# A change to a kernel

A Trainium2 kernel in raw Bass. Each change is traced through the code before it is run; then its result is given, and at the end why.

## The inputs

From the reference program:

~~~python
D_MODEL = 1024
BATCH = 1
SEQ = 256
DEPTH = 1
A_HEADS = 4
A_HEAD_DIM = 128
A_WIDTH = A_HEADS * A_HEAD_DIM
A_CHUNK = 128
B_WIDTH = 512
B_KERNEL = 31
C_HEADS = 8
C_NOPE = 64
C_ROPE = 32
C_QK_DIM = C_NOPE + C_ROPE
C_VDIM = 64
C_Q_RANK = 384
C_KV_RANK = 256
Q_BLOCK = 128
ROPE_THETA = 10000.0
N_BRANCHES = 3
N_EXPERTS = 16
EXPERT_FF = 1536
CAPACITY_FACTOR = 2
EPS = 1e-6
IN_SIZES = (
    A_WIDTH,
    A_WIDTH,
    A_WIDTH,
    A_WIDTH,
    4 * A_HEADS,
    2 * B_WIDTH,
    C_Q_RANK,
    C_KV_RANK,
    C_ROPE,
    N_BRANCHES * D_MODEL,
)
IN_WIDTH = int(sum(IN_SIZES))
IN_OFFSETS = tuple(int(o) for o in np.cumsum(IN_SIZES)[:-1])
GDN_HEADS = 4
GDN_DK = 128
GDN_DV = 128
HG_HEADS = 4
HG_DK = 128
HG_DV = 128
GDN_QK = GDN_HEADS * GDN_DK
GDN_V = GDN_HEADS * GDN_DV
HG_K = HG_HEADS * HG_DK
HG_V = HG_HEADS * HG_DV
D_MIX = GDN_V + HG_V
D_IN = 2 * GDN_QK + 2 * GDN_V + 2 * GDN_HEADS + 2 * HG_K + 2 * HG_V
CONV_K = 4
CHUNK = 64
N_EXPERTS_2 = 64
TOP_K = 8
def setup_inputs(seed=0):
    out = dict(first_inputs(seed))
    for name, value in second_inputs(seed + 1).items():
        if name != "x":
            out[name + "_2"] = value
    return out
def setup_inputs(seed=0):
    import zlib
    import numpy as np
    out = dict(_drawn_inputs(seed))
    spreads = {}
    factors = {'conv_ln_b': 8.355,
     'cq_norm_g': 6.627,
     'ckv_norm_g': 3.955,
     'q_norm_g': 7.836,
     'k_norm_g': 4.671,
     'norm1_w_2': 3.488,
     'gdn_norm_w_2': 23.901,
     'hg_lb_2': 4.297,
     'hg_norm_w_2': 21.193,
     'final_norm_w_2': 8.706,
     'a_norm_g': 7.57,
     'conv_b': 5.151,
     'conv_ln_g': 8.0,
     'ffn_norm_g': 5.501,
     'norm2_w_2': 7.29,
     'router_bias_2': 5.324}
    for name, (base, spread) in spreads.items():
        noise = np.random.default_rng([zlib.crc32(name.encode()), seed]).standard_normal(out[name].shape)
        drawn = base * np.exp(spread * noise) if base else spread * noise
        out[name] = __import__('jax').numpy.asarray(drawn.astype(out[name].dtype))
    for name, factor in factors.items():
        out[name] = (out[name] * factor).astype(out[name].dtype)
    return out
~~~

## The kernel

This version passes the check below. Parts that the changes do not touch are left out, as marked.

~~~python
from contextlib import ExitStack
import numpy as np
import concourse.bass as bass
from concourse import mybir
from concourse.alu_op_type import AluOpType as ALU
F32 = mybir.dt.float32
F32R = mybir.dt.float32r
ACT = mybir.ActivationFunctionType
AX = mybir.AxisListType
P = 128
S = 256
TT = S // P
D = 1024
KD = D // P
EPS = 1e-6
PC = 2048
SLOTS = 12
N_MIX1, MIX1_SLOTS = 59, 9
LATER = [(N_MIX1 - 9 + i) % 9 for i in range(5)] + [9, 10, 11] + [(N_MIX1 - 4 + i) % 9 for i in range(4)]
def slot_of(n):
    return n % MIX1_SLOTS if n < N_MIX1 else LATER[(n - N_MIX1) % SLOTS]
def landings(n):
    if n < N_MIX1:
        return n // MIX1_SLOTS + 1
    return sum(1 for i in range(N_MIX1) if i % MIX1_SLOTS == slot_of(n)) + (n - N_MIX1) // SLOTS + 1
# ... lines 26 to 55 left out
N_PIECES = 43 + 24 + 18 * E1 + 21 + 3
# ... lines 57 to 69 left out
def build(nc, x_in, stream_in, experts_in, vec_in, cst_in, finw_in, out, order, e1_groups=E1 // 4):
    ctx = ExitStack()
    with ctx:
# ... lines 73 to 75 left out
        def sem(name):
            if name not in sems:
                sems[name] = ctx.enter_context(nc.semaphore(name))
            return sems[name]
# ... lines 80 to 83 left out
        ring, ring_r = zip(*(twice(f"piece{i}", PC) for i in range(SLOTS)))
# ... lines 85 to 91 left out
        WORK = 16500
        work, work_r = (v.ap() for v in twice("work", WORK))
# ... lines 94 to 101 left out
        def cols(base, at, *dims):
            n = int(np.prod(dims))
            v = base[:, at:at + n]
            if len(dims) == 2:
                v = v.rearrange("p (a b) -> p a b", a=dims[0])
            if len(dims) == 3:
                v = v.rearrange("p (a b c) -> p a b c", a=dims[0], b=dims[1])
            if len(dims) == 4:
                v = v.rearrange("p (a b c d) -> p a b c d", a=dims[0], b=dims[1], c=dims[2])
            return v
# ... lines 112 to 147 left out
        landed = [sem(f"landed{i}") for i in range(SLOTS)]
        piece_used = sem("piece_used")
# ... lines 150 to 155 left out
        w0 = 0
# ... lines 157 to 160 left out
        merged = cols(work, w0, 8, S)
        w0 += 8 * S
        v_ext = cols(work, w0, TT, AH, AD + 1)
        w0 += TT * AH * (AD + 1)
        so_t = cols(work, w0, TT, AH * AD)
        w0 += TT * AH * AD
        gtmp = cols(work, w0 + 1536, 2, 512)
        u_pad = cols(work, w0, 4, S + BK - 1)
        w0 += 4 * (S + BK - 1)
        sig_u = cols(work, w0, 4, S)
        qk_t = cols(work, w0, TT, 2 * CH, CQK)
        prob = [cols(work, w0 + 512 * i, TT, S) for i in range(2)]
# ... lines 173 to 176 left out
        qkT = cols(work, w0, 2 * CH, S)
        qk_sq = cols(work, w0, TT, 2 * CH, CQK)
        junk = work[:, w0:w0 + CQR]
        warg = [work[:, w0 + 768 * i:w0 + 768 * (i + 1)] for i in range(2)]
        h_t = cols(work, w0 + 1536, TT, AH, AD)
        w0 += 2 * CH * S
        rows = {r: work[0:64, w0 + S * i:w0 + S * (i + 1)] for i, r in enumerate((0, 1, 3, 4, 5))}
        rows[2] = rows[0]
        w0 += 5 * S
# ... lines 186 to 191 stand in the diff
        rs_c, ss_c, hss, hrs = small[:, 4:8], small[:, 8:12], small[:, 16:24], small[:, 24:32]
        qkss, qkrs, acol, fcol = small[:, 32:64], small[:, 64:96], small[:, 96:112], small[:, 112:128]
        smax, ssum, den = small[:, 128:144], small[:, 144:160], small[:, 160:162]
        w0 = 0
        onehot = cols(work_r, w0, TT, E1 * CAP)
        weighted = cols(work, w0 + 1024, TT, E1 * CAP)
        backT = cols(work, w0 + 2048, 4, S)
        xg = cols(work, w0 + 3072, KD, E1 * CAP)
        w0 += 3072 + KD * E1 * CAP
        xe = [cols(work, w0 + 256 * i, KD, CAP) for i in range(2)]
# ... lines 202 to 212 left out
        xn_high, xn_low = (cols(work_r, w0 + 76 + TT * D * i, TT, D) for i in range(2))
        assert w0 + 76 + 2 * TT * D <= WORK
# ... lines 215 to 218 left out
        oT2 = cols(flat, 0, KD, S)
        w0 = 0
# ... lines 221 to 234 left out
        grow = [work[0:GH, s0 + 6144 + S * i:s0 + 6144 + S * (i + 1)] for i in range(3)]
        vb, kbe, wT, uu = Ti, Xi[:, 0:4], Xi[:, 4:8], Lm
# ... lines 237 to 242 stand in the diff
        nexpa = small[0:GH, 76:77]
        oss, ors = small[:, 80:90], small[:, 90:100]
        x_high, x_low = (cols(work_r, TT * D * i, TT, D) for i in range(2))
        w0 = 2 * TT * D
        xg2 = [cols(work, w0 + KD * S * i, KD, S) for i in range(2)]
        w0 += 2 * KD * S
        onehot2 = [cols(work_r, w0 + TT * S * i, TT, S) for i in range(2)]
# ... lines 250 to 258 left out
        oneT = [cols(work_r, w0 + S * i, TT, P) for i in range(3)]
        w0 += 3 * S
        posT, gateT = work[0:E2, w0:w0 + S], work[0:E2, w0 + S:w0 + 2 * S]
        y_high, y_low = work_r[:, w0:w0 + D], work_r[:, w0 + D:w0 + 2 * D]
# ... lines 263 to 283 left out
        assert w0 <= WORK, w0
# ... lines 285 to 294 left out
        def _(pe):
            def piece(name):
                n = len(order)
                order.append(name)
                pe.wait_ge(landed[slot_of(n)], 16 * landings(n))
                return ring[slot_of(n)].ap()
            def release(ins, name=None):
                ins.then_inc(piece_used, 1)
                if name:
                    products[name] = (products[name][0], piece_used, len(order))
# ... lines 305 to 317 left out
            def turn(name, blocks, readers=1):
                ps = fill(name, readers)
                for i, (src, n) in enumerate(blocks):
                    m = src.shape[1]
                    last = pe.transpose(ps[0:m, i * n:(i + 1) * n], src, ident[0:n, 0:n])
                complete(last, name)
            def token_major(name, width):
                w = cols(piece(name), 0, KD, S)
                ps = fill(name)
                for t in range(TT):
                    for k in range(KD):
                        last = pe.matmul(ps[:, t * S:t * S + width], xnT[:, k, t * P:(t + 1) * P],
                                         w[:, k, 0:width], start=(k == 0), stop=(k == KD - 1))
                release(last, name)
            def feature_major(name, blocks=2):
                w = cols(piece(name), 0, KD, S)
                ps = fill(name)
                for b in range(blocks):
                    for k in range(KD):
                        last = pe.matmul(ps[:, b * S:(b + 1) * S], w[:, k, b * P:(b + 1) * P],
                                         xnT[:, k, :], start=(k == 0), stop=(k == KD - 1))
                release(last, name)
            def half_of(name, b):
                w = cols(piece(name) if b == 0 else ring[slot_of(order.index(name))].ap(), 0, KD, S)
                ps = fill(name) if b == 0 else held(name)
                for k in range(KD):
                    last = pe.matmul(ps[:, b * S:(b + 1) * S], w[:, k, b * P:(b + 1) * P], xnT[:, k, :],
                                     start=(k == 0), stop=(k == KD - 1))
                if b:
                    release(last, name)
            def turn_x(name, n, meanwhile=None):
# ... lines 349 to 351 left out
                        turn(f"{name}{t}{hk}", [(xn_t[:, t, (4 * hk + i) * P:(4 * hk + i + 1) * P], P)
                                                for i in range(4)])
# ... lines 354 to 369 stand in the diff
            def score(h):
                ps = fill(f"sc{h}")
# ... lines 372 to 388 left out
            def memory(h):
# ... lines 390 to 392 left out
                for d in range(2):
                    ps = fill(f"mem{h}{d}")
                    for t in range(TT):
                        for n, (c, kt) in enumerate(parts[d][t]):
# ... lines 397 to 401 left out
            def modulate():
                q = modulated[0]
                modulated[0] += 1
                for b in range(2):
                    w = cols(piece(f"ada{2 * q + b}"), 0, KD, S)
                    if b == 0:
                        ps = fill(f"ada_parts{q}")
                    for kk in range(2):
                        for j in range(4):
                            k = 4 * kk + j
                            last = pe.matmul(ps[32 * j:32 * (j + 1), b * S:(b + 1) * S],
                                             cact[:, k:k + 1].to_broadcast([P, 32]), w[:, k, :],
                                             start=(kk == 0), stop=(kk == 1))
# ... lines 415 to 425 left out
            w = cols(piece("F0"), 0, KD, S)
            ps = fill("gates_a")
            for half in range(2):
                for k in range(KD):
                    last = pe.matmul(ps[0:64, half * S:(half + 1) * S],
                                     w[:, k, half * 64:half * 64 + 64], xnT[:, k, :],
                                     start=(k == 0), stop=(k == KD - 1))
# ... lines 433 to 438 left out
            for i, n in enumerate((256, 256, 160)):
# ... lines 440 to 512 left out
            for i, r in enumerate((2, 4)):
# ... lines 514 to 539 left out
            for j in range(4):
# ... lines 541 to 544 left out
                for i in range(3):
                    if i != 1:
                        wy = piece(f"y{j}{i}")
                    w = cols(wy, 1024 * (i % 2), 4, S)
                    src = (hT, uc, oT)[i]
                    ps = fill(f"y{j}{i}_")
                    for b in range(2):
                        for k in range(4):
# ... lines 553 to 560 stand in the diff
                for k in range(KD):
                    last = pe.matmul(ps[:, t * E1:(t + 1) * E1], xnT[:, k, t * P:(t + 1) * P],
                                     V("router", k * E1, (k + 1) * E1), start=(k == 0), stop=(k == KD - 1))
# ... lines 564 to 570 left out
            for k in range(KD):
# ... lines 572 to 584 left out
            def piece_in_loop(n, it, rounds):
                pe.wait_ge(landed[slot_of(n)], it * (16 * rounds) + 16 * landings(n))
                return ring[slot_of(n)].ap()
            drain_banks()
            first1 = len(order)
            pe.nop().then_inc(sem("scattered"), 1)
            def gate_up(n, it, e, i):
# ... lines 592 to 595 left out
                for p in range(12):
# ... lines 597 to 599 left out
                    for c in range(4):
                        k, m, t = (4 * p + c) // 6, (4 * p + c) // 3 % 2, (4 * p + c) % 3
                        last = pe.matmul(bank[2 * m + i % 2][CAP * t:CAP * (t + 1), :], xe[i % 2][:, k, :],
                                         w[:, c, :], start=(k == 0), stop=(k == KD - 1))
                    last.then_inc(piece_used, 1)
# ... lines 605 to 612 left out
            def down(n, it, e, j):
                pe.wait_ge(sem("hiddenT_ready"), e + 1)
                for q in range(6):
# ... lines 616 to 623 left out
                    last.then_inc(piece_used, 1)
# ... lines 625 to 669 left out
            def weighted_keys(n):
                if n:
                    pe.wait_ge(sem("level_ready"), n)
                kk, qq = (hk, hq) if n == 0 else (hK, hQ)
# ... lines 674 to 728 left out
            for h in range(GH):
                ps = fill(f"kk{h}")
                q, k = qkv[:, h, :], qkv[:, 4 + h, :]
                for t in range(TT):
                    tile = slice(t * P, (t + 1) * P)
# ... lines 734 to 736 left out
                complete(last, f"kk{h}")
# ... lines 738 to 773 left out
            def per_head(name, terms):
                ps = fill(name)
                for h in range(GH):
                    pairs = terms(h)
                    for n, (l, r) in enumerate(pairs):
# ... lines 779 to 792 left out
            for g in range(4):
                ps = fill(f"gate_rows{g}")
                for i in range(4):
                    j = 32 + 4 * g + i
                    last = pe.matmul(ps[:, i * P:(i + 1) * P], modc[:, j:j + 1].to_broadcast([P, P]), ident,
# ... lines 798 to 809 stand in the diff
                for k in range(KD):
                    last = pe.matmul(ps[:, t * E2:(t + 1) * E2], xnT[:, k, t * P:(t + 1) * P],
                                     V("router2", k * E2, (k + 1) * E2), start=(k == 0), stop=(k == KD - 1))
            complete(last, "router2")
            drain_banks()
            first2 = len(order)
            def next_piece(n):
                pe.wait_ge(landed[slot_of(n)], 16 * landings(n))
                return ring[slot_of(n)].ap()
            order.extend(["sha", "shb", "shd"])
            for part in range(2):
                w = cols(next_piece(first2 + part), 0, 4, 2 * DE)
                for t in range(TT):
                    for kk in range(4):
                        k = 4 * part + kk
                        last = pe.matmul((H_BANK, Y_BANK)[t], xnT[:, k, t * P:(t + 1) * P], w[:, kk, :],
                                         start=(k == 0), stop=(k == KD - 1))
                    if part and t == 0:
                        last.then_inc(sem("shared_up"), 1)
                last.then_inc(piece_used, 1)
# ... lines 830 to 863 left out
            last.then_inc(piece_used, 1)
# ... lines 865 to 875 left out
            def gather(b, q, out_):
                pe.wait_ge(sem("onehot2_ready"), b + 1)
                for kk in range(2):
                    k = 2 * q + kk
                    for t in range(TT):
                        for part in (x_high, x_low):
                            last = pe.matmul(out_[:, kk * S:(kk + 1) * S], part[:, t, k * P:(k + 1) * P],
# ... lines 883 to 890 left out
            def gate_up2(g):
# ... lines 892 to 894 left out
                for part in range(2):
                    w = [cols(next_piece(n), 0, 4, 2 * DE) for n in ups[g][part]]
                    for kk in range(4):
                        k = 4 * part + kk
                        for i in range(len(slots)):
# ... lines 900 to 902 left out
                            if kk == 3:
                                last.then_inc(piece_used, 1)
            def down2(g, half):
                width, slots = GROUPS[g]
                w = [cols(next_piece(n), 0, 2, D) for n in downs[g]]
                for f in range(2):
                    for i in range(len(slots)):
# ... lines 910 to 912 left out
                        if f and half:
                            last.then_inc(piece_used, 1)
# ... lines 915 to 964 left out
        def _(act):
# ... lines 966 to 979 left out
            def read_parts(q):
                act.wait_ge(*full(f"ada_parts{q}"))
                act.activation(ada_parts[:, 512 * (q % 2):512 * (q % 2 + 1)], held(f"ada_parts{q}"),
                               ACT.Copy).then_inc(emptied(f"ada_parts{q}"), 1)
            def read_modulation(n):
                act.wait_ge(*full(f"mod{n}"))
                act.activation(modc[:, 8 * n:8 * n + 8], held(f"mod{n}")[:, 0:8],
                               ACT.Copy).then_inc(emptied(f"mod{n}"), 1)
            def read_gate(i, j):
                act.wait_ge(*full(f"g{j}{i}"))
                act.activation(branch_gate(i, j), held(f"g{j}{i}"), ACT.Copy).then_inc(emptied(f"g{j}{i}"), 1)
# ... lines 991 to 1001 left out
            for i, n in enumerate((256, 256, 160)):
                act.wait_ge(*full(f"lat{i}"))
                act.activation(c_t[:, :, 256 * i:256 * i + n], cols(held(f"lat{i}"), 0, TT, S)[:, :, 0:n],
                               ACT.Copy).then_inc(emptied(f"lat{i}"), 1)
# ... lines 1006 to 1016 left out
            for h in range(AH):
                act.wait_ge(*full(f"F{h + 5}"))
                act.activation(fqk[:, 2 * h:2 * h + 2, :], cols(held(f"F{h + 5}"), 0, 2, S),
                               ACT.Copy).then_inc(emptied(f"F{h + 5}"), 1)
# ... lines 1021 to 1056 left out
            for half in range(2):
                for t in range(TT):
                    act.wait_ge(*full(f"uq{t}{half}"))
                    act.activation(qk_t[:, t, 4 * half:4 * half + 4, :],
                                   cols(held(f"uq{t}{half}"), 0, 4, CQK),
                                   ACT.Copy).then_inc(emptied(f"uq{t}{half}"), 1)
# ... lines 1063 to 1066 left out
            for t in range(TT):
                for half in range(2):
# ... lines 1069 to 1072 left out
                    act.activation(vc_t[:, t, 4 * half:4 * half + 4, :], kv[:, :, CN:CN + CV],
                                   ACT.Copy).then_inc(emptied(f"ukv{t}{half}"), 1)
# ... lines 1075 to 1084 left out
            for g in (0, 2, 1, 3):
                for t in range(TT):
                    act.wait_ge(*full(f"hT{g}{t}"))
                    ins = act.activation(qkT[0:CQK, 4 * g:4 * g + 4, t * P:(t + 1) * P],
                                         cols(held(f"hT{g}{t}"), 0, 4, P)[0:CQK], ACT.Copy)
# ... lines 1090 to 1106 left out
            def read_output(i):
                act.wait_ge(*full(f"o{i}"))
                steps.link(act.activation(oT[:, i, :], held(f"o{i}")[:, 0:S], ACT.Copy))
# ... lines 1110 to 1115 left out
            for h in range(CH):
# ... lines 1117 to 1130 left out
                steps.link(act.activation(probT[h % 2].rearrange("p t s -> p (t s)"), held(f"pT{h}"),
                                          ACT.Copy))
# ... lines 1133 to 1151 left out
            for i in range(3):
                if i:
                    act.wait_ge(*full(f"g3{i}"))
                    act.activation(branch_gate(i, 3), held(f"g3{i}"), ACT.Sigmoid).then_inc(emptied(f"g3{i}"), 1)
                for j in range(3 if i else 4):
# ... lines 1157 to 1162 stand in the diff
            act.activation(aff, aff, ACT.Exp).then_inc(sem("affinity_exp"), 1)
            act.wait_ge(sem("x_normed"), 2)
            act.activation(xn_high, xn_t, ACT.Copy).then_inc(sem("xn_high_ready"), 1)
            for k in range(1, KD, 2):
                act.wait_ge(*full(f"xg{k}"))
                steps.link(act.activation(xg[:, k, :], held(f"xg{k}"), ACT.Copy,
# ... lines 1169 to 1171 left out
            for t in range(TT):
                act.wait_ge(*full(f"backT{t}"))
                steps.link(act.activation(backT[:, :, t * P:(t + 1) * P], cols(held(f"backT{t}"), 0, 4, P),
                                          ACT.Copy))
# ... lines 1176 to 1178 left out
            first1 = order.index("e0gu0")
            act.nop().then_inc(sem("outputs_read"), 1)
            def gate_of(it, j):
                done = first1 + 12 if j == 0 else it * 72 + (first1 + 6 + 18 * j)
                act.wait_ge(piece_used, done)
# ... lines 1184 to 1187 left out
            def outputs_of(it, last_group):
                act.wait_ge(piece_used, it * 72 + (first1 + (72 if last_group else 84)))
                act.wait_ge(sem("scattered"), it * 4 + 1)
                for half in range(2):
                    ins = act.activation(y_now[:, half * 512:(half + 1) * 512], bank[4 + half], ACT.Copy)
# ... lines 1193 to 1202 left out
            def read(name, out_, width=512, func=ACT.Copy, **kw):
                act.wait_ge(*full(name))
                n = out_.shape[0]
                act.activation(out_, held(name)[0:n, 0:width], func, **kw).then_inc(emptied(name), 1)
            def put(name, out_, **kw):
                read(name, out_, **kw)
# ... lines 1209 to 1250 left out
            for i in range(2):
                act.wait_ge(*full(f"U{i}"))
                for t in range(TT):
                    ins = act.activation(iB[:, 4 * t + 2 * i:4 * t + 2 * i + 2, :],
                                         cols(held(f"U{i}"), t * S, 2, P), ACT.Copy)
# ... lines 1256 to 1267 left out
            for n in range(1, 9):
                act.wait_ge(sem("level_args"), n)
                act.activation(hE, hE, ACT.Exp).then_inc(sem("level_exps"), 1)
                if n <= 6:
                    name = f"S{n + 4}"
                    act.wait_ge(*full(name))
                    act.activation(pad2[:, 2 * (n - 1):2 * n, CONV2 - 1:], cols(held(name), 0, 2, S),
                                   ACT.Copy).then_inc(emptied(name), 1)
# ... lines 1276 to 1289 left out
            for h in range(GH):
                act.wait_ge(*full(f"bc{h}"))
                steps.mark(act.activation(egb[:, h, :], held(f"bc{h}")[:, P:2 * P], ACT.Exp))
                steps.mark(act.activation(dec[:, 2 * h:2 * h + 2, :], cols(held(f"bc{h}"), 0, 2, P), ACT.Copy))
                act.activation(attnT[:, 2 * h:2 * h + 2, :], cols(held(f"bc{h}"), S, 2, P),
                               ACT.Copy).then_inc(emptied(f"bc{h}"), 1)
# ... lines 1296 to 1321 left out
            for n in range(1, LEVELS):
                for half in range(2):
                    if n > 1:
                        act.wait_ge(*full(f"XU{n - 1}{half}"))
                    put(f"X{n}{half}", wide(Xi)[:, 512 * half:512 * (half + 1)])
                    act.nop().then_inc(sem("X_ready"), 1)
# ... lines 1328 to 1333 stand in the diff
            put("wT", wide(wT))
            act.wait_ge(*full("oA0"))
            put("state", wide(S1))
# ... lines 1337 to 1341 left out
                                              ACT.Square, accum_out=oss[:, 4 * t + h:4 * t + h + 1]))
            steps.mark(inverse_root(ors[:, 0:8], oss[:, 0:8], P))
            steps.mark(inverse_root(ors[:, 8:10], oss[:, 8:10], HH * P))
# ... lines 1345 to 1354 stand in the diff
            act.preload_act_table_set("sigmoid_and_others")
            act.wait_ge(sem("x_normed"), 4)
            act.activation(x_high, xn_t, ACT.Copy).then_inc(sem("x_high_ready"), 1)
# ... lines 1358 to 1363 left out
            for t in range(TT):
                if t == 0:
                    act.wait_ge(sem("shared_up"), 1)
                else:
                    act.wait_ge(piece_used, first2 + 2)
                act.activation(silu2[t], (H_BANK, Y_BANK)[t][:, 0:DE], ACT.Silu).then_inc(sem("silu2"), 1)
            for t in range(TT):
                act.wait_ge(sem("turned2"), TT)
                act.activation(hid2T[t], cols(T_BANK, t * DE, 2, P), ACT.Copy).then_inc(sem("hiddenT2_ready"), 1)
            act.wait_ge(sem("tabled"), TABLED["slot_gates"])
            act.activation(slot_gate, cols(T_BANK, 0, TT, NS), ACT.Copy).then_inc(sem("slot_gate_ready"), 1)
# ... lines 1375 to 1381 left out
            def gates_of(g):
                act.activation(gate_junk, T_BANK[:, S:2 * S], ACT.Copy,
                               accum_out=place_gate[:, g:g + 1]).then_inc(sem("place_gate_ready"), 1)
            def y_of(g, half):
                act.wait_ge(sem("y_full") if half == 0 else piece_used,
# ... lines 1387 to 1389 left out
                act.activation(y_high[:, half * 512:(half + 1) * 512], Y_BANK,
                               ACT.Copy).then_inc(sem("y_high_ready"), 1)
# ... lines 1392 to 1395 left out
            for g in range(N_GROUPS + 1):
                b, q = g // 2 + 1, 2 * (g % 2)
                if g < N_GROUPS:
                    act.wait_ge(piece_used, first2 + 3 + used_after_up(g))
# ... lines 1400 to 1406 left out
                if g < N_GROUPS:
                    act.wait_ge(sem("turned2"), TT + g + 2)
                    act.activation(hid2T[g % 2], cols(T_BANK, 0, 2, P), ACT.Copy).then_inc(sem("hiddenT2_ready"), 1)
# ... lines 1410 to 1420 left out
        def _(dve):
            steps = Steps(dve, sem("vector_steps"))
# ... lines 1423 to 1554 left out
            for i, o in enumerate((acol, fcol)):
# ... lines 1556 to 1622 left out
            for t in range(TT):
                dve.wait_ge(*full(f"memT{t}"))
                steps.link(tt(hT[:, :, t * P:(t + 1) * P], cols(held(f"memT{t}"), 0, 4, P),
# ... lines 1626 to 1631 stand in the diff
                    dve.wait_ge(sem("branch_gates"), i + 1)
                    dve.wait_ge(*was_emptied(f"g{j}{i}"))
                    mj = merged[:, 2 * j:2 * j + 2, :].rearrange("p b s -> p (b s)")
                    steps.link(tt(mj if i == 0 else gtmp[:, i - 1, :], branch_gate(i, j), held(f"y{j}{i}_"),
                                  ALU.mult))
# ... lines 1637 to 1643 stand in the diff
                    v = x_t[:, t, n * 512:(n + 1) * 512]
                    steps.link(tt(v, v, held(f"wo{t}{n}"), ALU.add))
                    dve.nop().then_inc(emptied(f"wo{t}{n}"), 1)
# ... lines 1647 to 1652 left out
            steps.link(tt(aff, lg, spread(mx1, E1), ALU.subtract))
# ... lines 1654 to 1660 left out
            tt(xn_low, xn_t, xn_high, ALU.subtract).then_inc(sem("xn_low_ready"), 1)
# ... lines 1662 to 1683 left out
            for k in range(0, KD, 2):
# ... lines 1685 to 1688 left out
            first1 = order.index("e0gu0")
# ... lines 1690 to 1695 left out
            def hiddenT_of(it, j):
                dve.wait_ge(sem("hidden_turned"), it * 4 + (j + 1))
                dve.wait_ge(piece_used, it * 72 + (first1 + 12 + 18 * (j - 1)))
# ... lines 1699 to 1718 left out
            def read_modulated(name, weight, shift, scale):
                steps.link(stt(scol1, scale, 1.0, weight, ALU.add, ALU.mult))
                dve.nop().then_inc(sem("scales_ready"), 1)
                for t in range(TT):
                    out_ = xnT[:, 0:4, t * P:(t + 1) * P]
# ... lines 1724 to 1727 left out
                    tt(out_, out_, spread(shift[:, 0:4], P), ALU.add).then_inc(sem("xnT_ready"), 1)
# ... lines 1729 to 1731 left out
            tt(lb, V("lb0"), V("lb1"), ALU.subtract).then_inc(sem("lb_diff"), 1)
# ... lines 1733 to 1831 left out
            for h in range(GH):
                steps.link(dve.tensor_copy(glast[:, h:h + 1], dec[:, 2 * h, P - 1:P]))
                for t in range(TT):
                    v = dec[:, 2 * h + t, :]
                    steps.mark(ts(v, v, gcol[:, 4 * t + h:4 * t + h + 1], 0.0, ALU.subtract, ALU.min))
# ... lines 1837 to 1839 left out
            steps.mark(tt(tcol, glast, gcol[:, 0:4], ALU.subtract))
# ... lines 1841 to 1852 left out
            for h in range(GH):
                dve.wait_ge(*full(f"kk{h}"))
                v = slice(2 * h, 2 * h + 2)
                steps.mark(tt(LT[:, v, :], LT[:, v, :], cols(held(f"kk{h}"), 0, 2, P), ALU.mult))
                steps.mark(tt(attnT[:, v, :], dec[:, v, :], cols(held(f"kk{h}"), S, 2, P), ALU.mult))
                steps.settle()
                dve.nop().then_inc(emptied(f"kk{h}"), 1)
            for h in range(GH):
                dve.wait_ge(*was_emptied(f"bc{h}"))
            for i in range(2):
                h4 = slice(4 * i, 4 * i + 4)
                steps.mark(tt(Lm[:, h4, :], LT[:, h4, :], repeated(C("levels", 0, P), 4), ALU.mult))
            for i in range(2):
                h4 = slice(4 * i, 4 * i + 4)
                steps.settle()
                tt(Ui[:, h4, :], repeated(ident, 4), Lm[:, h4, :], ALU.subtract).then_inc(sem("U_ready"), 1)
            dve.wait_ge(sem("U_ready"), 2)
            for n in range(1, LEVELS):
# ... lines 1871 to 1880 left out
                if n < LEVELS - 1:
                    for i in range(2):
                        h4 = slice(4 * i, 4 * i + 4)
                        dve.wait_ge(*full(f"TX{n}{i}"))
                        tt(Ti[:, h4, :], Ti[:, h4, :], cols(held(f"TX{n}{i}"), 0, 4, P),
                           ALU.subtract).then_inc(emptied(f"TX{n}{i}"), 1)
                for i in range(2):
                    h4 = slice(4 * i, 4 * i + 4)
                    dve.wait_ge(*full(f"XU{n}{i}"))
                    steps.link(tt(Ui[:, h4, :], Ui[:, h4, :], cols(held(f"XU{n}{i}"), 0, 4, P),
                                  ALU.subtract))
# ... lines 1892 to 1894 left out
            steps.link(tt(kbe, k_t[:, 4:8, :], spread(ecol, P), ALU.mult))
            dve.nop().then_inc(sem("vb_ready"), 1)
# ... lines 1897 to 1906 stand in the diff
                steps.mark(tt(a, a, spread(ors[:, 4 * t:4 * t + 4], P), ALU.mult))
                steps.mark(ts(o_t[:, t, 512:1024], o_t[:, t, 512:1024], ors[:, 8 + t:9 + t], None, ALU.mult))
            steps.settle()
            for i in range(4):
# ... lines 1911 to 1924 stand in the diff
            for t in range(TT):
                for n in range(2):
                    dve.wait_ge(*full(f"wp{t}{n}"))
                    v, tmp = x_t[:, t, n * 512:(n + 1) * 512], ytmp[n]
                    steps.link(tt(tmp, held(f"wp{t}{n}"), gmod[:, n * 512:(n + 1) * 512], ALU.mult))
                    dve.nop().then_inc(emptied(f"wp{t}{n}"), 1)
# ... lines 1931 to 1990 left out
            for i, width in enumerate(WIDTHS):
# ... lines 1992 to 1996 left out
                steps.link(tt(keys, keys, taken, ALU.subtract))
                if 8 * (i + 1) in KNOWN:
                    fetch(KNOWN.index(8 * (i + 1)))
# ... lines 2000 to 2012 left out
            def onehot_of(b):
                for g in (2 * b, 2 * b + 1):
                    width, slots = GROUPS[g]
                    n, s0 = len(slots), slots[0]
                    for t in range(TT):
                        out_ = onehot2[b % 2][:, t, P * (g % 2):P * (g % 2 + 1)]
# ... lines 2019 to 2056 left out
            def y_rest_of(g, half):
                dve.wait_ge(sem("y_high_ready"), 2 * g + half + 1)
                c = slice(half * 512, (half + 1) * 512)
                tt(y_low[:, c], Y_BANK, y_high[:, c], ALU.subtract).then_inc(sem("y_low_ready"), 1)
# ... lines 2061 to 2101 left out
        def _(pool):
            pool.wait_ge(sem("xg_read"), KD)
            first1 = order.index("e0gu0")
            def load_tokens(it, j):
                pool.wait_ge(piece_used, it * 72 + max(first1 + 6 + 18 * (j - 2), first1 + 12 if j == 2 else 1))
# ... lines 2107 to 2124 left out
            for n in range(1, LEVELS):
                for i in range(2):
# ... lines 2127 to 2130 left out
                    h4 = slice(4 * i, 4 * i + 4)
                    nc.gpsimd.tensor_tensor(Lm[:, h4, :], LT[:, h4, :],
# ... lines 2133 to 2135 left out
            nc.gpsimd.tensor_tensor(x_low, xn_t, x_high, ALU.subtract).then_inc(sem("x_low_ready"), 1)
        @block.sync
        def _(sp):
            sp.dma_start(x_t, x_in.rearrange("o (t p) d -> p (o t) d", p=P)).then_inc(inputs_landed, 16)
            sp.dma_start(cst, cst_in).then_inc(inputs_landed, 16)
            sp.dma_start(vec, vec_in).then_inc(inputs_landed, 16)
            n_pieces = len(order)
            assert order.index("e0gu0") == N_MIX1
            for n in range(N_MIX1):
                if n >= MIX1_SLOTS:
                    sp.wait_ge(piece_used, n + 1 - MIX1_SLOTS)
                sp.dma_start(ring[slot_of(n)].ap(), stream_in[n]).then_inc(landed[slot_of(n)], 16)
            for m in range(SLOTS):
                if m < 5:
                    sp.wait_ge(piece_used, N_MIX1 - 9 + m + 1)
                elif m < 8:
                    sp.wait_ge(sem("merged_ready"), 4)
                else:
                    sp.wait_ge(piece_used, N_MIX1 - 4 + (m - 8) + 1)
                n = N_MIX1 + m
                sp.dma_start(ring[slot_of(n)].ap(), stream_in[n]).then_inc(landed[slot_of(n)], 16)
            full_rounds = (n_pieces - N_MIX1) // SLOTS
            with sp.Fori(1, full_rounds) as i:
                for m in range(SLOTS):
                    sp.wait_ge(piece_used, i * SLOTS + (N_MIX1 + m + 1 - SLOTS))
                    sp.dma_start(ring[LATER[m]].ap(), stream_in[i * SLOTS + (N_MIX1 + m)]
                                 ).then_inc(landed[LATER[m]], 16)
            for n in range(N_MIX1 + full_rounds * SLOTS, n_pieces):
                sp.wait_ge(piece_used, n + 1 - SLOTS)
                sp.dma_start(ring[slot_of(n)].ap(), stream_in[n]).then_inc(landed[slot_of(n)], 16)
            def expert_piece(n, s, part):
                e = sp.value_load(fetched[0:1, s:s + 1], min_val=0, max_val=2 * E2 - 1)
# ... lines 2168 to 2173 stand in the diff
                if g < N_GROUPS:
                    slots = GROUPS[g][1]
                    while slots[-1] >= ([0] + KNOWN)[stages]:
                        stages += 1
                    sp.wait_ge(sem("owners_known"), stages)
# ... lines 2179 to 2186 left out
            for t in range(TT):
                sp.wait_ge(sem("out_ready"), t + 1)
                sp.dma_start(out[0, t * P:(t + 1) * P], xn_t[:, t, :]).then_inc(sem("stored"), 16)
            sp.wait_ge(sem("stored"), 16 * TT)
def k_major(w):
    return w.reshape(w.shape[0] // P, P, w.shape[1]).transpose(1, 0, 2)
def layout(a):
# ... lines 2194 to 2209 left out
    for j in range(4):
        c = slice(j * P, (j + 1) * P)
        c2 = slice(BW + j * P, BW + (j + 1) * P)
# ... lines 2213 to 2220 left out
    for half in range(2):
# ... lines 2222 to 2231 left out
    for q in range(4):
        pieces[f"wo{q}"] = k_major(a["w_out"][0][S * q:S * (q + 1)]).reshape(P, -1)
        pieces[f"wp{q}"] = k_major(a["w_out_2"][0][S * q:S * (q + 1)]).reshape(P, -1)
    ada = a["w_ada_2"][0]
    for i, kind in enumerate((0, 1, 3, 4, 2, 5)):
# ... lines 2237 to 2313 left out
def make(nc, **kw):
    order = []
# ... lines 2316 to 2332 left out
def kernel(**inputs):
# ... lines 2334 to 2336 left out
    order = make(nc, n_pieces=N_PIECES)
# ... lines 2338 to 2340 left out
~~~

## The check

Each version is built for the chip and then run in the instruction-level simulator with its race detector on. The run must end, and the outputs must be finite and agree with the reference within bounds. A version can fail by a data race, a semaphore race, a deadlock, NaN or inf, wrong values, a read of memory that it has not written, or a refusal by the build. The simulator fills memory that was never written with NaN and refuses most reads of bytes that still belong to an earlier tile.

## Change 1, to the kernel above

~~~diff
--- before.py
+++ after.py
@@ -186,6 +186,10 @@
         assert w0 <= WORK, w0
         def branch_gate(i, j):
             return ring[MIX1_SLOTS + i].ap()[:, 512 * j:512 * (j + 1)]
+        at_parts = 5 * S + 8 * S
+        merged_high, merged_low = (cols(work_r, at_parts + 2048 * i, KD, S) for i in range(2))
+        wo_high = [work_r[:, at_parts + 2048 * i:at_parts + 2048 * (i + 1)] for i in (2, 3)]
+        assert at_parts + 4 * 2048 <= WORK
         ada_parts = gmod[:, D:2 * D]
         quarters = small[:, 248:249]
         ones_row = C("ones", 0, 1).to_broadcast([P, S])
@@ -237,6 +241,7 @@
         S1, vnew, qd, ktail = dec[:, 0:4], dec[:, 4:8], LT[:, 0:4], LT[:, 4:8]
         assert s0 + 7168 <= WORK, s0
         egb = cols(work, 0 + 2048, GH, P)
+        oT2_high, oT2_low = cols(work_r, 0, KD, S), cols(work_r, 3 * (S + 3) * 4 + 12 * S + 1024, KD, S)
         lb, oml, scol1 = small[:, 32:36], small[:, 36:40], small[:, 40:48]
         gcol, bcol = small[:, 48:56], small[:, 56:64]
         glast, ecol, tcol = small[:, 64:68], small[:, 68:72], small[:, 72:76]
@@ -354,16 +359,19 @@
                 if meanwhile:
                     meanwhile()
                 pe.wait_ge(sem("xnT_ready"), 4 * n)
-            def project(name, src):
+            def project(name, high, low, w_high, first):
                 outs = [(t, n, fill(f"{name}{t}{n}")) for t in range(TT) for n in range(2)]
                 for q in range(4):
-                    w = cols(piece(f"{name}{q}"), 0, 2, 1024)
+                    piece(f"{name}{q}")
+                    wh, wl = (cols(v, 0, 2, 1024) for v in (w_high[q], ring_r[slot_of(len(order) - 1)].ap()))
+                    pe.wait_ge(sem("w_rest"), first + q + 1)
+                    pe.wait_ge(sem("factor_low"), first + q + 1)
                     for t, n, ps in outs:
                         for kk in range(2):
                             k = 2 * q + kk
-                            last = pe.matmul(ps, src[:, k, t * P:(t + 1) * P],
-                                             w[:, kk, n * 512:(n + 1) * 512],
-                                             start=(k == 0), stop=(k == KD - 1))
+                            for i, (x, v) in enumerate(((high, wh), (low, wh), (high, wl))):
+                                last = pe.matmul(ps, x[:, k, t * P:(t + 1) * P], v[:, kk, n * 512:(n + 1) * 512],
+                                                 start=(k == 0 and i == 0), stop=(k == KD - 1 and i == 2))
                         if q == 3 and (t, n) != (1, 1):
                             complete(last, f"{name}{t}{n}")
                     release(last, f"{name}11" if q == 3 else None)
@@ -553,8 +561,7 @@
                             last = pe.matmul(ps[:, b * S:(b + 1) * S], w[:, k, b * P:(b + 1) * P],
                                              src[:, k, :], start=(k == 0), stop=(k == 3))
                     (release if i else complete)(last, f"y{j}{i}_")
-            pe.wait_ge(sem("merged_ready"), 4)
-            project("wo", merged)
+            project("wo", merged_high, merged_low, [wo_high[q % 2] for q in range(4)], 0)
             turn_x("xU", 2)
             ps = fill("router")
             for t in range(TT):
@@ -798,12 +805,12 @@
                                      start=True, stop=True)
                 complete(last, f"gate_rows{g}")
             pe.wait_ge(sem("o_ready"), 1)
-            for t in range(TT):
-                for half in range(2):
+            for half in range(2):
+                for t in range(TT):
                     turn(f"oo{t}{half}", [(o_t[:, t, (4 * half + i) * P:(4 * half + i + 1) * P], P)
                                           for i in range(4)])
-            pe.wait_ge(sem("oT2_ready"), 4)
-            project("wp", oT2)
+            w_high = [ring_r[slot_of(N_PIECES + q)].ap() for q in range(4)]
+            project("wp", oT2_high, oT2_low, w_high, 4)
             turn_x("xW", 4)
             ps = fill("router2")
             for t in range(TT):
@@ -1157,6 +1164,19 @@
                     act.wait_ge(*was_emptied(f"g{j}{i}"))
                 early = ring[MIX1_SLOTS + i].ap()[:, 0:(1536 if i else PC)]
                 act.activation(early, early, ACT.Sigmoid).then_inc(sem("branch_gates"), 1)
+            def weights_high(name, q, out_):
+                n = order.index(f"{name}{q}")
+                act.wait_ge(landed[slot_of(n)], 16 * landings(n))
+                act.activation(out_, ring[slot_of(n)].ap(), ACT.Copy).then_inc(sem("w_high"), 1)
+            for q in range(2):
+                weights_high("wo", q, wo_high[q])
+            for j in range(4):
+                act.wait_ge(sem("merged_ready"), j + 1)
+                act.activation(merged_high[:, 2 * j:2 * j + 2, :], merged[:, 2 * j:2 * j + 2, :],
+                               ACT.Copy).then_inc(sem("factor_high"), 1)
+            for q in range(2, 4):
+                act.wait_ge(piece_used, order.index(f"wo{q - 2}") + 1)
+                weights_high("wo", q, wo_high[q % 2])
             act.preload_act_table_set("natural_log_exp_and_others")
             square_sums(2, updates=1)
             act.wait_ge(sem("logits_shifted"), 1)
@@ -1328,6 +1348,10 @@
                 if n <= TT:
                     steps.link(act.activation(wide(hq)[:, 0:512], o_t[:, n - 1, 512:1024], ACT.Square,
                                               accum_out=oss[:, 7 + n:8 + n]))
+                else:
+                    q = n - TT - 1
+                    act.wait_ge(piece_used, N_PIECES + q - SLOTS + 1)
+                    weights_high("wp", q, ring_r[slot_of(N_PIECES + q)].ap())
             for t in range(TT):
                 put(f"u{t}", wide(uu)[:, 512 * t:512 * (t + 1)])
                 act.nop().then_inc(sem("u_ready"), 1)
@@ -1345,10 +1369,18 @@
             steps.settle()
             act.nop().then_inc(sem("o_rstd"), 1)
             first2 = order.index("sha")
-            for g in range(4):
+            def read_gate_rows(g):
                 act.wait_ge(*full(f"gate_rows{g}"))
                 act.activation(gmod[:, 512 * g:512 * (g + 1)], held(f"gate_rows{g}"),
                                ACT.Copy).then_inc(emptied(f"gate_rows{g}"), 1)
+            for g in range(2):
+                read_gate_rows(g)
+            for half in range(2):
+                act.wait_ge(sem("oT2_ready"), 2 * half + 2)
+                h4 = slice(4 * half, 4 * half + 4)
+                act.activation(oT2_high[:, h4, :], oT2[:, h4, :], ACT.Copy).then_inc(sem("factor_high"), 1)
+            for g in range(2, 4):
+                read_gate_rows(g)
             square_sums(4, updates=2)
             act.dma_start(finw, finw_in).then_inc(sem("final_w_landed"), 16)
             modulated_rest("xW")
@@ -1626,6 +1658,14 @@
                               spread(V("a_g"), P), ALU.mult))
                 dve.nop().then_inc(emptied(f"memT{t}"), 1)
                 dve.nop().then_inc(sem("memT_ready"), 1)
+            def factor_low(j, low, whole, high):
+                dve.wait_ge(sem("factor_high"), j + 1)
+                v = slice(2 * j, 2 * j + 2)
+                tt(low[:, v, :], whole[:, v, :], high[:, v, :], ALU.subtract).then_inc(sem("factor_low"), 1)
+            def weights_rest(name, q, n_high, high):
+                n = order.index(f"{name}{q}")
+                dve.wait_ge(sem("w_high"), n_high + 1)
+                tt(ring_r[slot_of(n)].ap(), ring[slot_of(n)].ap(), high, ALU.subtract).then_inc(sem("w_rest"), 1)
             for j in range(4):
                 for i in range(3):
                     dve.wait_ge(*full(f"y{j}{i}_"))
@@ -1637,7 +1677,14 @@
                     dve.nop().then_inc(emptied(f"y{j}{i}_"), 1)
                     if i:
                         steps.link(tt(mj, mj, gtmp[:, i - 1, :], ALU.add))
+                    if i == 1 and j:
+                        factor_low(j - 1, merged_low, merged, merged_high)
+                    if i == 2 and j < 2:
+                        weights_rest("wo", j, j, wo_high[j])
                 dve.nop().then_inc(sem("merged_ready"), 1)
+            factor_low(3, merged_low, merged, merged_high)
+            for q in range(2, 4):
+                weights_rest("wo", q, q, wo_high[q % 2])
             for t in range(TT):
                 for n in range(2):
                     dve.wait_ge(*full(f"wo{t}{n}"))
@@ -1897,10 +1944,14 @@
             for n in (4, 5):
                 dve.wait_ge(*was_emptied(f"mod{n}"))
             tt(modc[:, 32:48], modc[:, 32:48], V("b_ada", 32, 48), ALU.add).then_inc(sem("mod_ready"), 1)
+            for q in range(2):
+                weights_rest("wp", q, 4 + q, ring_r[slot_of(N_PIECES + q)].ap())
             dve.wait_ge(*full("wS"))
             steps.link(tt(vnew, uu[:, 4:8, :], cols(held("wS"), 0, 4, P), ALU.subtract))
             dve.nop().then_inc(emptied("wS"), 1)
             dve.nop().then_inc(sem("vnew_ready"), 1)
+            for q in range(2, 4):
+                weights_rest("wp", q, 4 + q, ring_r[slot_of(N_PIECES + q)].ap())
             dve.wait_ge(sem("o_rstd"), 1)
             for t in range(TT):
                 a = o_t[:, t, 0:512].rearrange("p (h d) -> p h d", h=GH)
@@ -1911,14 +1962,19 @@
                 dve.wait_ge(*was_emptied(f"U{i + 2}"))
             steps.link(tt(wide(o_t), wide(o_t), wide(z_gate), ALU.mult))
             dve.nop().then_inc(sem("o_ready"), 1)
-            for t in range(TT):
-                for half in range(2):
+            for half in range(2):
+                for t in range(TT):
                     dve.wait_ge(*full(f"oo{t}{half}"))
                     steps.link(tt(oT2[:, 4 * half:4 * half + 4, t * P:(t + 1) * P],
                                   cols(held(f"oo{t}{half}"), 0, 4, P),
                                   spread(V("og", 4 * half, 4 * half + 4), P), ALU.mult))
                     dve.nop().then_inc(emptied(f"oo{t}{half}"), 1)
                     dve.nop().then_inc(sem("oT2_ready"), 1)
+            for half in range(2):
+                h4 = slice(4 * half, 4 * half + 4)
+                dve.wait_ge(sem("factor_high"), 4 + half + 1)
+                tt(oT2_low[:, h4, :], oT2[:, h4, :], oT2_high[:, h4, :],
+                   ALU.subtract).then_inc(sem("factor_low"), 2)
             first2 = order.index("sha")
             for g in range(4):
                 dve.wait_ge(*was_emptied(f"gate_rows{g}"))
@@ -2168,6 +2224,7 @@
                 sp.wait_ge(piece_used, n + 1 - SLOTS)
                 sp.dma_start(ring[slot_of(n)].ap(), experts_in[(e % E2) * 3 + part],
                              cond=e < E2).then_inc(landed[slot_of(n)], 16)
+            sp.wait_ge(piece_used, order.index("wp3") + 1)
             stages = 0
             n = n_pieces
             for g in range(N_GROUPS + 1):
~~~

### Trace

1. The diff by hunk.
 - Layout 1: `at_parts = 13*S = 3328`; `merged_high`, `merged_low` and `wo_high[0..1]` are placed in `work_r`, 2048 columns each.
 - Layout 2: `oT2_high` at 0, `oT2_low` at 3108 + 3072 + 1024 = 7204.
 - PE `project`: three products per block, waiting on `w_rest` and `factor_low` in place of `merged_ready`/`oT2_ready`.
 - PE callers: both calls changed; the `oo` turns now run half first.
 - ACT: `weights_high`, factor copies, wp copies in the levels loop, and a reordered `gate_rows` read.
 - DVE: `factor_low`, `weights_rest`, the wp rests, and the reordered `oT2` writes.
 - SP: one wait for wp3 before the expert pieces.

2. Layout 1 in columns of `work`. `merged_high` is 3328..5376, `merged_low` 5376..7424, `wo_high[0]` 7424..9472 and `wo_high[1]` 9472..11520. The assert compares 3328 + 8192 = 11520 with 16500, so the build accepts it. The assert says nothing about what else lives there.

3. What is still live there? Let X be where `merged` starts; lines 157 to 160, which move `w0` before it, are left out. `merged` takes 8*256 = 2048, `v_ext` 2*4*129 = 1032 and `so_t` 2*512 = 1024. At `gtmp = cols(work, w0 + 1536, 2, 512)`, `w0` is therefore X + 4104, and `gtmp` is X + 5640 .. X + 6664. The expression `5 * S + 8 * S` reads as X = 1280 plus the size of `merged`. That gives `gtmp` 6920..7944: `gtmp[:,0,:]` is 6920..7432 and `gtmp[:,1,:]` is 7432..7944.

4. Can the hidden lines move `gtmp` clear of 3328..11520? The printed additions after it are 1144 (`u_pad`), 4096 (`qkT`) and 1280 (`rows`), so the total is at least X + 4104 + 6520 = X + 10624, provided lines 173 to 176 do not lower `w0`. `assert w0 <= WORK` gives X <= 5876. The start of `gtmp` then lies between 5640 and 11516, always inside the new region. An overlap follows for every X. With X = 1280 it covers `merged_low` from column 1544 of its 2048 (k = 6 and 7) and columns 0..520 of `wo_high[0]`.

5. Is the `merged_low` part of the overlap harmful? Its k = 6, 7 are written by `factor_low(3, ...)` after the j loop on the vector engine, behind `factor_high` 4, which needs `merged_ready` 4. The last `gtmp` read precedes that increment and goes through `steps.link`. That half is closed by `steps.link`.

6. Is `wo_high[0]` filled while `gtmp` is in use? The activation queue runs the three sigmoids, each incrementing `branch_gates`, then `weights_high("wo", 0, wo_high[0])`. Its only wait is `landed[slot_of(n)]`. The index of wo0 is 55, since four wo pieces end at N_MIX1 = 59. The sync queue issues it after `piece_used` 55 + 1 - 9 = 47. The eight y pieces are 47..54, so wo0 can land before the first y product is finished.

7. The vector queue in the first trip: j = 0, i = 0 writes `merged`. i = 1 waits `branch_gates` 2 and writes `gtmp[:,0,:]`. i = 2 waits `branch_gates` 3, writes `gtmp[:,1,:]` = 7432..7944 and reads it in `tt(mj, mj, gtmp[:, i - 1, :], ALU.add)`. Only then does `weights_rest("wo", 0, ...)` wait on `w_high` 1. `branch_gates` 3 is incremented before the `wo_high[0]` write, so it does not cover that write. Nothing makes the activation write wait for the vector engine's `gtmp` traffic. Two engines write the same columns, and the vector engine reads them, with no order between them. The Trainium skill's architecture overview says the engines are independent and that unsynchronised access to the same memory is a real hazard.

8. Later trips. At j = 1, i = 1 the vector engine writes `gtmp[:,0,:]` again, covering `wo_high[0]` columns 0..8; i = 2 covers columns 8..520; likewise for j = 2 and 3. The tensor engine reads `wo_high[0]` in `project` after `w_rest` 1 and `factor_low` 1, and `factor_low(0)` is issued at j = 1, i = 1. Since `project` is issued after all y products, its read can also meet the last `gtmp` accesses for j = 3. Even without the race, the first 520 columns of the high part would hold gate products instead of weights. Those values are finite, but wrong.

9. Does a release or a bank handshake close step 7? `was_emptied(g...)`, `full(y...)` and `emptied(y...)` concern PSUM and the gate ring. The printed activation code between the third sigmoid and `weights_high` has no wait on `merged_ready` or on `emptied` of a y bank. The first `merged_ready` wait comes after both `weights_high` calls. The suspicion stands.

10. wo_high reuse for q = 2, 3: `act.wait_ge(piece_used, order.index(f"wo{q - 2}") + 1)` makes the activation engine wait for the tensor engine's release. That release is on the last product of the piece, and products complete in order. The vector engine's rest had to precede those products through `w_rest`. This reuse holds.

11. wp buffers: N_PIECES = 43 + 24 + 288 + 21 + 3 = 379. `slot_of(379 + q)` is LATER[(320 + q) % 12] = LATER[8..11]. The previous occupant is 367 + q, and the wait is `piece_used` 379 + q - 12 + 1 = 368 + q, which matches. The wp pieces are 372..375, with LATER indices 1..4, and sha, shb, shd take 5..7, so slots do not meet. The new sync wait for wp3 keeps the expert loads out of those slots.

12. wp counts: `factor_low` after wo is 4; each wp half adds 2, so 6 and 8 meet `first + q + 1` = 5, 6, 7, 8. `factor_high` 5 and 6 come from the two half copies, and `w_high` reaches 8. The `oT2_ready` thresholds 2 and 4 match the new half-first order. `oT2_high` 0..2048 ends where `egb` begins. Whether 7204..9252 is dead by then depends on left-out lines and is not judged.

13. Weighing. The `gtmp`/`wo_high[0]` overlap follows from the printed sizes and X = 1280, and the unordered pair exists on every schedule. The overwritten weights would be wrong values too, but the race detector meets the conflict in the first merge trip. The forecast is a data race between the activation write of `wo_high[0]` and the vector accesses to `gtmp`. The remaining doubt is whether a left-out line lowers `w0` or rebinds `gtmp`.

Verdict before the run: it fails with a data race (chance of passing: 10 in 100).

### Result

The version failed with a data race.

~~~text
RaceCondition: Single-core race (core 0)
WRITE(work) without proper synchronization with prior op WRITE(work_r) which is Activation instruction #128, but this WRITE is only synchronized with Activation instructions through #125.
Prior Instruction I-6691 : ACT Activation wait:S[landed1]>=112 out=[dt.float32r@work_r_set+7424:[[16500, 128], [1, 2048]]] in=[dt.float32@piece1_set:[[2048, 128], [1, 2048]], 0, 1, 0] func=ActivationFunctionType.Copy  update:S[w_high]++1
Current Instruction I-8372 : DVE TensorTensor wait:S[bank_emptied6]>=6 out=[dt.float32@work_set+6920:[[16500, 128], [1, 512]]] in=[dt.float32@piece10_set:[[2048, 128], [1, 512]], dt.float32@bank2_set:[[512, 128], [1, 512]]] op=AluOpType.mult  update:S[vector_steps]++1
~~~

## Trying a fix

Steps 4 and 6 to 8 found this fault. The earlier access is activation #128, writing `wo_high[0]` at 7424 for 2048 columns; the current one is the vector multiply into `gtmp[:,0,:]`, 6920 for 512. They share 7424..7432, but synchronisation reaches only #125. A repair must keep `gtmp` outside `wo_high` and inside space that is filled late.

~~~diff
--- before.py
+++ after.py
@@ -165,5 +165,5 @@
         so_t = cols(work, w0, TT, AH * AD)
         w0 += TT * AH * AD
-        gtmp = cols(work, w0 + 1536, 2, 512)
+        gtmp = cols(work, w0 + 1528, 2, 512)
         u_pad = cols(work, w0, 4, S + BK - 1)
         w0 += 4 * (S + BK - 1)
@@ -1673,9 +1673,9 @@
                     dve.wait_ge(*was_emptied(f"g{j}{i}"))
                     mj = merged[:, 2 * j:2 * j + 2, :].rearrange("p b s -> p (b s)")
-                    steps.link(tt(mj if i == 0 else gtmp[:, i - 1, :], branch_gate(i, j), held(f"y{j}{i}_"),
+                    steps.link(tt(mj if i == 0 else gtmp[:, 0, :], branch_gate(i, j), held(f"y{j}{i}_"),
                                   ALU.mult))
                     dve.nop().then_inc(emptied(f"y{j}{i}_"), 1)
                     if i:
-                        steps.link(tt(mj, mj, gtmp[:, i - 1, :], ALU.add))
+                        steps.link(tt(mj, mj, gtmp[:, 0, :], ALU.add))
                     if i == 1 and j:
                         factor_low(j - 1, merged_low, merged, merged_high)
~~~

The only `gtmp` slice in the merge becomes 6912..7424, exactly k = 6 and 7 of `merged_low`. `factor_low(0)` to `factor_low(2)` end at 6912, `wo_high[0]` starts at 7424, and `factor_low(3)` follows the last linked add. Reusing one slice for i = 1 and 2 relies on `steps.link`, as the existing add does. Left-out users of the other new regions, above all `oT2_low` at 7204, remain the main risk; passing is somewhat more likely than not. Chance of passing: 62 in 100.

The patched version passed the check.

The pass confirms the new place for the merge products and the single slice for i = 1 and 2; the patched version was not run on a chip. The patch cures the fault and gives up only the separate slices. The declaration still reserves a second slice, 7424..7936, inside `wo_high[0]`; no printed line uses it, so one slice could be declared. "Inside space that is filled late" is too strict: space that nothing else fills meanwhile would also serve. "Must keep `gtmp` outside `wo_high`" is too strict as well: the activation engine could instead wait for `merged_ready` 4 before it writes `wo_high[0]`, if both `weights_rest` calls and the `factor_low` calls of the j loop, which wait for that write or for later activation increments, were also moved behind the j loop.

## Why change 1 failed

The rule, from the message: a write needs synchronization with another engine's earlier write to the same bytes. Before the change the activation engine made no such copies, and `steps.link` put the vector engine's own `gtmp` accesses in order. A chip would be harmed: the Trainium skill's overview says engines run independently and unsynchronised access is a real hazard, and later trips overwrite the weights' high part.

The trace in hindsight. Step 7 decided the case and holds, resting on the layout of steps 3 and 4. It dwelt on `gtmp[:,1,:]`; the reported pair is the slice at i = 1 of the same trip, which it also names as written. X = 1280, read in step 3 from `5 * S + 8 * S`, is confirmed by 6920 = 1280 + 5640, which settles the doubt that a left-out line moves `gtmp`. The y pieces as 47..54 in step 6 rest on left-out lines; wo0 as piece 55 agrees with 112 = 16*7. Step 5's reasoning, that `factor_low(3, ...)` comes after the last `gtmp` read, is what the patched version builds on. Step 8's overwritten weights were not run separately; keeping `gtmp` accesses out of `wo_high[0]` removes them too. Steps 11 and 12 agree with the passing run; whether 7204..9252 is dead by then rests on left-out lines, though the run met no fault there.

To carry over. When a change lays new buffers over a shared work area, list every older view in that range still used at that time, and check that the new writer waits for its last use, or that the older view is next used, beginning with a write, only after the new contents were last read; an assert on the total size does not show this.
